# A change to a kernel

A Trainium2 kernel in raw Bass. Each change is traced through the code before it is run; then its result is given, and at the end why.

## The inputs

From the reference program:

~~~python
D_MODEL = 1024
BATCH = 1
SEQ = 512
DEPTH = 2
MIX_WIDTH = 2 * D_MODEL
RET_WIDTH = MIX_WIDTH // 4
SSD_WIDTH = MIX_WIDTH // 2
FOX_WIDTH = MIX_WIDTH // 4
RET_HEAD_DIM = 128
RET_HEADS = RET_WIDTH // RET_HEAD_DIM
SSD_HEAD_DIM = 64
SSD_HEADS = SSD_WIDTH // SSD_HEAD_DIM
SSD_GROUPS = 2
SSD_STATE = 128
CONV_K = 4
CONV_DIM = SSD_WIDTH + 2 * SSD_GROUPS * SSD_STATE
FOX_HEAD_DIM = 64
FOX_HEADS = FOX_WIDTH // FOX_HEAD_DIM
CHUNK = 128
Q_BLOCK = 128
ROPE_BASE = 10000.0
EPS = 1e-6
IN_SIZES = (RET_WIDTH, RET_WIDTH, RET_WIDTH, RET_WIDTH,
            CONV_DIM, SSD_HEADS, SSD_WIDTH,
            FOX_WIDTH, FOX_WIDTH, FOX_WIDTH, FOX_WIDTH,
            FOX_HEADS)
N_IN = sum(IN_SIZES)
IN_OFFSETS = tuple(int(v) for v in np.cumsum(IN_SIZES)[:-1])
D_MIX = D_MODEL
D_FF = 2816
NSA_HEADS = 8
NSA_KV_GROUPS = 2
NSA_HEAD_DIM = 64
NSA_GROUP_SIZE = NSA_HEADS // NSA_KV_GROUPS
NSA_OUT = NSA_HEADS * NSA_HEAD_DIM
NSA_KV_DIM = NSA_KV_GROUPS * NSA_HEAD_DIM
def setup_inputs(seed=0):
    out = dict(first_inputs(seed))
    for name, value in second_inputs(seed + 1).items():
        if name != "x":
            out[name + "_2"] = value
    return out
def setup_inputs(seed=0):
    import zlib
    import numpy as np
    out = dict(_drawn_inputs(seed))
    spreads = {}
    factors = {'norm_g': 5.457,
     'conv_b': 6.82,
     'd_skip': 114.6,
     'ssd_norm_g': 8.0,
     'b_forget': 3.563,
     'final_g': 2.686,
     'cmp_pe_2': 5.096,
     'gla_wa2_2': 3.189,
     'gla_ba_2': 8.0,
     'gla_norm_g_2': 7.535}
    for name, (base, spread) in spreads.items():
        noise = np.random.default_rng([zlib.crc32(name.encode()), seed]).standard_normal(out[name].shape)
        drawn = base * np.exp(spread * noise) if base else spread * noise
        out[name] = __import__('jax').numpy.asarray(drawn.astype(out[name].dtype))
    for name, factor in factors.items():
        out[name] = (out[name] * factor).astype(out[name].dtype)
    return out
~~~

## The kernel

This version passes the check below. Parts that the changes do not touch are left out, as marked.

~~~python
from collections import Counter
from contextlib import ExitStack
import numpy as np
import concourse.bass as bass
from concourse import mybir
from concourse.alu_op_type import AluOpType as ALU
F32 = mybir.dt.float32
F32R = mybir.dt.float32r
I32 = mybir.dt.int32
ACT = mybir.ActivationFunctionType
AX = mybir.AxisListType
P = 128
# ... lines 13 to 15 left out
KD = D // P
# ... lines 17 to 22 left out
EPS = 1e-6
# ... lines 24 to 26 left out
HG = SH // SG
CONV_K = 4
FH, FD = 8, 64
# ... lines 30 to 54 left out
def spread(ap, n):
    return ap.unsqueeze(2).broadcast_to([ap.shape[0], ap.shape[1], n])
def repeat(ap, n):
    return ap.unsqueeze(1).broadcast_to([ap.shape[0], n, ap.shape[1]])
class Stream:
# ... lines 60 to 69 left out
    def split(self, n, columns=0):
# ... lines 71 to 98 left out
def build(nc, dr, out):
    ctx = ExitStack()
    with ctx:
# ... lines 102 to 107 left out
        def sem(name):
            if stages:
                named[name] += 1
                s = stages[-1].stack.enter_context(nc.semaphore(f"{name}_of_{named[name]}"))
                stages[-1].sems.append(s)
                return s
            s = holder[0].enter_context(nc.semaphore(name))
            scope.append(s)
            return s
# ... lines 117 to 140 left out
        PS = ctx.enter_context(nc.psum_tensor("PS", [P, 8, 512], F32))
# ... lines 142 to 148 left out
        X = split3(x_all[:, :], KD)
        XS = xs_all[:, :].rearrange("p (a k t) -> p a k t", a=2, k=KD)
# ... lines 151 to 188 left out
        class Project:
# ... lines 190 to 194 left out
            def feature_major(self, source, ncols, tiles, ktiles=KD):
                u = self.stream.add(source, ktiles * ncols, self.projected, len(self.jobs) + len(tiles))
                first = len(self.jobs)
# ... lines 198 to 200 left out
            def token_major(self, source, ncols):
                u = self.stream.add(source, KD * ncols, self.projected, len(self.jobs) + NT)
                first = len(self.jobs)
# ... lines 204 to 206 left out
            def token_halves(self, sources):
                first = len(self.jobs)
# ... lines 209 to 308 left out
        tokens = lambda a, k: XS[:, a, k, :]
        class Attention:
# ... lines 311 to 344 left out
            def weigh(self, pe, s):
# ... lines 346 to 359 left out
            def exponential(self, act, s):
# ... lines 361 to 364 left out
                act.activation(self.p[:, s % 2, 0:n], self.sm[:, s % 2, 0:n], ACT.Exp,
                               bias=self.nm[:, s:s + 1], scale=-1.0,
                               accum_out=self.rs[:, s:s + 1]).then_inc(self.prob, 1)
            def scalar(self, act):
                for s in range(1, self.steps):
                    self.exponential(act, s)
            def vector(self, dve, finish_gate, finish_tile):
# ... lines 372 to 379 left out
                def copy(s):
                    n = self.width(s)
                    dve.wait_ge(self.turned, s + 1)
                    if s >= 2:
                        dve.wait_ge(self.weighted, s - 1)
                    dve.tensor_copy(self.pt[:, s % 2, 0:n], PS[:, 6 + s % 2, 0:n]).then_inc(self.copied, 1)
# ... lines 386 to 397 left out
        class PairedAttention:
            def __init__(self, name, branches, q, kd, vf, buf):
# ... lines 400 to 406 left out
                self.copied = (self.copied, sem(f"{name}_second_copied"))
# ... lines 408 to 410 left out
            def tiles_of(self, s):
                first = self.before(s)
                return [(first, NT - 1 - s % 3, 0)] if s % 3 < 2 else [(first, 1, 0), (first + 1, 0, 2 * P)]
# ... lines 414 to 429 left out
                last.then_inc(self.scored, 1)
            def turn(self, pe, s, b):
                n = len(self.tiles_of(s))
# ... lines 433 to 438 stand in the diff
                last.then_inc(self.turned, 1)
# ... lines 440 to 446 stand in the diff
                    for t in range(i + 1):
                        for b in range(2):
                            last = pe.matmul(PS[64 * b:64 * b + 64, 6, i * P:(i + 1) * P], self.vf(w, j // 2, t),
# ... lines 450 to 452 left out
            def tensor(self, pe, after):
                for s in range(self.steps):
# ... lines 455 to 458 left out
                    if s >= 1:
                        self.weigh(pe, s - 1)
                    after(s)
                self.weigh(pe, self.steps - 1)
            def exponentials(self, act, s):
                done = 2 * self.before(s)
                for b in range(2):
                    for tile, i, at in self.tiles_of(s):
                        done += 1
                        n = (i + 1) * P
                        act.wait_ge(self.smax, done)
                        act.activation(self.p[:, s % 2, b, at:at + n], self.p[:, s % 2, b, at:at + n], ACT.Exp,
                                       bias=self.nm[:, 2 * tile + b:2 * tile + b + 1], scale=-1.0,
                                       accum_out=self.rs(tile, b)).then_inc(self.prob, 1)
            def scalar(self, act, take):
                def copy(s):
                    n = self.blocks(s) * P
                    act.wait_ge(self.turned, 2 * s + 2)
                    if s >= 2:
                        act.wait_ge(self.weighted, s - 1)
                    act.copy(self.pt[:, s % 2, 1, 0:n], PS[:, 5, 0:n]).then_inc(self.copied[1], 1)
                for s in range(self.steps):
                    if s:
                        self.exponentials(act, s)
                        copy(s - 1)
                    if s >= 2 and (s - 1) % 3 == 0:
                        take(act, (s - 1) // 3 - 1)
                copy(self.steps - 1)
                take(act, self.steps // 3 - 1)
            def vector(self, dve, after):
                def maximum(s):
                    dve.wait_ge(self.scored, s + 1)
                    if s >= 2:
                        dve.wait_ge(self.turned, 2 * (s - 1))
                    for b in range(2):
                        for tile, i, at in self.tiles_of(s):
                            n = (i + 1) * P
                            dve.tensor_tensor_reduce(self.p[:, s % 2, b, at:at + n], PS[:, 2 * (s % 2) + b, at:at + n],
                                                     const("causal")[:, T - n:T], -(HD ** -0.5), 3.0e38, ALU.add, ALU.min,
                                                     self.nm[:, 2 * tile + b:2 * tile + b + 1]).then_inc(self.smax, 1)
                def copy(s):
                    n = self.blocks(s) * P
                    dve.wait_ge(self.turned, 2 * s + 1)
                    if s >= 2:
                        dve.wait_ge(self.weighted, s - 1)
                    dve.tensor_copy(self.pt[:, s % 2, 0, 0:n], PS[:, 4, 0:n]).then_inc(self.copied[0], 1)
                maximum(0)
                for s in range(self.steps):
                    if s + 1 < self.steps:
                        maximum(s + 1)
                    copy(s)
                    after(s)
        COS, SIN = spec[:, C1N:C1N + T], spec[:, C1N + T:C1N + 2 * T]
        first = ExitStack()
# ... lines 513 to 515 left out
        M = split3(m_all[:, :], 16)
# ... lines 517 to 520 left out
        SHIFT, STATS, DELTA, RSTD = 2, 3, 6, 7
# ... lines 522 to 546 left out
        class InputNorm(RmsNorm):
# ... lines 548 to 562 left out
            def root(self, act):
                act.wait_ge(self.spread, 1)
                act.activation(stats[:, 4:8], PS[:, STATS:STATS + NT, 0:1].rearrange("p c o -> p (c o)"), ACT.Sqrt,
                               bias=EPS).then_inc(self.squared, 1)
# ... lines 567 to 608 left out
        class Modulated:
# ... lines 610 to 614 left out
            def vector(self, dve):
                n = self.norm
                dve.wait_ge(n.spread, self.spreads)
                for k in range(KD + 1):
                    if k < KD:
                        dve.scalar_tensor_tensor(self.tile(k), X[:, k, :], amul[:, k:k + 1], PS[:, RSTD, :],
                                                 ALU.mult, ALU.mult).then_inc(n.scaled, 1)
                    if k:
                        dve.wait_ge(n.high, k)
                        dve.scalar_tensor_tensor(XS[:, 1, k - 1, :], self.tile(k - 1), msb[:, k - 1:k],
                                                 XS[:, 0, k - 1, :].bitcast(F32), ALU.add,
                                                 ALU.subtract).then_inc(n.low, 1)
            def scalar(self, act):
                n = self.norm
                for k in range(KD):
                    act.wait_ge(n.scaled, k + 1)
                    act.activation(XS[:, 0, k, :], self.tile(k), ACT.Identity,
                                   bias=msb[:, k:k + 1]).then_inc(n.high, 1)
# ... lines 633 to 636 left out
            def vector(self, dve):
                dve.wait_ge(self.norm.spread, self.spreads)
                for k in range(KD):
                    dve.scalar_tensor_tensor(X[:, k, :], X[:, k, :], par[:, k:k + 1], PS[:, RSTD, :],
                                             ALU.mult, ALU.mult).then_inc(self.norm.scaled, 1)
            def scalar(self, act):
                for k in range(KD):
                    act.wait_ge(self.norm.scaled, k + 1)
                    act.copy(XS[:, 0, k, :], X[:, k, :]).then_inc(self.high, 1)
# ... lines 646 to 707 left out
        def retention(block, l, streams, before, B, free):
# ... lines 709 to 737 left out
            jq, jg, jv = J["rq"], J["rg"], J["rv"]
            nj = J["dtf"]
            @block.sync
            def _(sp):
                sp.wait_ge(*free)
                for n in range(2):
                    sp.dma_start(gate[:, n, 0:UNIT], gate_rows(l, n)).then_inc(s_gl[n], 16)
                stream.send(sp, RAW, 4)
                for n in range(2, NADA - NEARLY):
                    sp.wait_ge(s_gu, 2 * (n - 1))
                    sp.dma_start(gate[:, n % 2, 0:UNIT], gate_rows(l, n)).then_inc(s_gl[n % 2], 16)
                    stream.send(sp, RAW, 4 + n - 1)
                stream.send(sp, RAW, streams.end_r + 2 * SLOTS)
            @block.gpsimd
            def _(pool):
                if not l:
                    pool.wait_ge(stream.low, stream.split(1))
                stream.lower(pool, RAW, WP, streams.end_r + SLOTS)
# ... lines 756 to 880 left out
        def scan_and_attend(block, l, streams, norm, after):
# ... lines 882 to 887 left out
            s_fb = sem("fox_bias_rows_ready")
# ... lines 889 to 944 left out
            Ft = M[0:FH, 6, :]
            ssq, rst = small[:, 480:484], small[:, 484:488]
            jd, jb, jx, jv, jg, jz, jq, jk, je = (J[x] for x in ("dtf", "bc", "xs", "fv", "fg", "z", "fq", "fk", "out"))
# ... lines 948 to 950 left out
            nm, rs, rinv = (xt_[:, 6 * T:6 * T + 32], xt_[:, 6 * T + 32:6 * T + 64],
                            split3(xt_[:, 6 * T + 64:6 * T + 80], 2))
            att = Attention("fox", FH, q, lambda h: k[:, h, :],
# ... lines 954 to 963 left out
            def _(sp):
# ... lines 965 to 981 left out
                for b in range(2):
                    sp.wait_ge(stream.low, stream.split(n - 1 + b))
# ... lines 984 to 986 left out
            def _(pool):
                pool.memset(pre[:, :, 0:3], 0.0).then_inc(s_pad, 1)
                stream.lower(pool, RAW, WP, streams.end_in + SLOTS)
                pool.wait_ge(projected, je)
                pool.wait_ge(s_rn2, 1)
                for k_ in range(12):
                    if k_ >= 4:
                        pool.wait_ge(s_ev, k_ - 3)
                    pool.tensor_copy(xs16[:, k_, :], M[:, k_, :]).then_inc(parts.high, 1)
                pool.wait_ge(att.scored, att.steps)
                for k_ in range(12):
                    pool.wait_ge(parts.high, k_ + 1)
                    pool.tensor_tensor(low16[:, k_, :], M[:, k_, :], xs16[:, k_, :].bitcast(F32),
                                       ALU.subtract).then_inc(parts.low, 1)
                stream.lower(pool, RAW, WP, len(stream.units))
                for b in range(2):
                    after.lower_first(pool, b)
            @block.tensor
            def _(pe):
                if l == 0:
                    proj.run(pe, jd, tokens)
                    proj.run(pe, jb, tokens)
                def turn_rates(pe):
                    pe.wait_ge(evacuated, jb)
                    for c in range(NT):
                        last = pe.transpose(PS[:, 7, c * 24:(c + 1) * 24], dtfT[:, c * P:(c + 1) * P],
# ... lines 1013 to 1019 stand in the diff
                    pe.matmul(PS[:, 4, 64 + c * SH:64 + (c + 1) * SH], ones, aa[:, c, :], start=True, stop=True)
                for c in range(NT):
# ... lines 1022 to 1024 left out
                for c in range(NT):
                    for b in range(c + 1):
                        last = pe.matmul(PS[0:FH, 6, c * P:(c + 1) * P], lg[:, b, 16:24],
                                         triu if b == c else ones, start=(b == 0), stop=(b == c))
                last.then_inc(s_sm, 1)
                proj.run(pe, jx, tokens)
# ... lines 1031 to 1149 left out
            def _(act):
# ... lines 1151 to 1234 left out
                def decays(s):
# ... lines 1236 to 1239 left out
                    for h in range(HG):
                        last = act.activation(seg[:, s % 2, h * P:(h + 1) * P],
                                              rows[:, s % 2, h * P:(h + 1) * P], ACT.Relu,
                                              bias=acum[:, c, g * HG + h:g * HG + h + 1], scale=-1.0)
# ... lines 1244 to 1302 left out
            def _(dve):
# ... lines 1304 to 1355 left out
                def scale_x(c):
                    if c >= 2:
                        dve.wait_ge(s_y, 2 * c - 2)
                    dve.tensor_tensor(split3(xdt[:, c % 2, :], SH), split3(xt[:, c, :], SH),
                                      spread(dtf[:, c, 0:16], SP), ALU.mult).then_inc(s_xd, 1)
                def weigh(s):
# ... lines 1362 to 1365 left out
                    dve.tensor_tensor(v, v, repeat(cb[:, g, c, :], HG), ALU.mult).then_inc(s_we, 1)
# ... lines 1367 to 1373 left out
                def combine(s):
# ... lines 1375 to 1385 left out
                    if c < NT - 1:
# ... lines 1387 to 1390 left out
                        else:
                            sv = split3(St[:, g, :], HG)
                            link(dve.tensor_tensor(sv, sv, spread(eto[:, c, hs], SP), ALU.mult))
                            dve.tensor_tensor(St[:, g, :], St[:, g, :], PS[:, 2 + g, :], ALU.add).then_inc(s_ss2, 1)
                        dve.wait_ge(s_ss2, n + 1)
                for s in range(8):
# ... lines 1397 to 1401 left out
                    weigh(s)
# ... lines 1403 to 1408 left out
                for c in range(NT):
                    dve.wait_ge(s_zm, NT + c + 1)
                    dve.sem_inc(s_yz, 1)
# ... lines 1412 to 1422 stand in the diff
                    dve.wait_ge(att.prob, 2 * FH * (n // 2 + 1))
                    link(dve.reciprocal(rinv[:, n % 2, :], att.of_tile(att.rs, n)))
                    link(dve.tensor_tensor(g, g, spread(rinv[:, n % 2, :], FD), ALU.mult))
                def finish_tile(n):
                    g = split3(fox_g[:, tiles[n], :], FH)
                    dve.wait_ge(att.weighted, 2 * FH * (n // 2 + 1))
                    dve.tensor_tensor(g, g, split3(PS[:, att.bank(tiles[n]), :], FH), ALU.mult).then_inc(att.taken, 1)
                    dve.wait_ge(att.taken, n + 1)
                att.vector(dve, finish_gate, finish_tile)
                dve.wait_ge(parts.low, 12)
                for k_ in range(12, 16):
                    dve.wait_ge(parts.high, k_ + 1)
                    dve.tensor_tensor(low16[:, k_, :], M[:, k_, :], xs16[:, k_, :].bitcast(F32),
                                      ALU.subtract).then_inc(parts.low, 1)
                def next_rows(u):
                    dve.wait_ge(s_nl[u % 3], 16 * (u // 3 + 1))
                    dot_rows(dve, next_ada[:, u % 3, :], scratch, c_row, raw_mod[:, 2 * u:2 * u + 2], s_nu, 2 * u)
                for m in range(KD):
# ... lines 1441 to 1446 left out
                    dve.wait_ge(projected, j + 1)
                    dve.scalar_tensor_tensor(X[:, m, :], PS[:, proj.bank(j), :], mod[:, 16 + m:17 + m], X[:, m, :],
                                             ALU.mult, ALU.add).then_inc(evacuated, 1)
# ... lines 1450 to 1459 stand in the diff
                            modulated(dve, link).then_inc(s_nu, 1)
                dve.wait_ge(projected, je + KD)
                after.round_first(dve, 1)
                norm.invert(dve, link)
            return s_nu, c_row
        NORM_STEPS = ([("scaled", m) for m in range(5)] + [("centred", m) for m in range(3)]
                      + [("scaled", m) for m in range(5, 8)]
                      + [("centred", 3), ("squares", 1), ("squares", 2), ("joined", 3), ("joined", 4), ("squares", 3),
                         ("joined", 5), ("squares", 4), ("joined", 6), ("squares", 5), ("squares", 6),
                         ("copied", 0), ("mean", 0), ("mean", 1), ("mean", 2), ("variance", 0), ("variance", 1), ("inverse", 0),
                         ("shifted", 0), ("shifted", 1)]
                      + [(x, k + 2 * (x == "shifted")) for k in range(KD) for x in ("ready", "shifted")
                         if x == "ready" or k + 2 < KD])
        NORM = {step: n + 1 for n, step in enumerate(NORM_STEPS)}
        SHIFT_SPREAD, MEAN_SUM, SQUARE_SUM, MEAN_SPREAD, INVERSE_SPREAD = range(1, 6)
        class LayerNorm:
            def __init__(self, name, work, banks, got, gain, bias):
                self.sq, self.dsum, self.qsum = work
                self.qb, self.db = banks
                self.got, self.gain, self.bias = got, gain, bias
                (self.spread, self.squared, self.moved, self.high, self.done, self.low) = (sem(f"{name}_{x}") for x in (
                    "sums_and_spreads", "squared_then_root", "vector_steps", "rounded", "tile_done", "split"))
                self.finished = (self.done, KD)
            def spread_shift(self, pe):
                pe.wait_ge(*self.got(1))
                pe.matmul(PS[:, SHIFT, :], of_two.broadcast_to([P, P]), X[:, 0, :], start=True, stop=False)
                pe.matmul(PS[:, SHIFT, :], of_two.broadcast_to([P, P]), X[:, 1, :], start=False,
                          stop=True).then_inc(self.spread, 1)
# ... lines 1488 to 1493 left out
            def first_sums(self, pe):
                pe.wait_ge(self.moved, NORM["joined", 6])
                pe.matmul(PS[:, DELTA, :], of_all.broadcast_to([P, P]), self.dsum, start=True, stop=False)
                self.column(pe, 0, self.dsum)
                pe.wait_ge(self.moved, NORM["squares", 6])
                self.column(pe, 1, self.qsum)
            def last_sums(self, pe, bank, fillers=2):
# ... lines 1501 to 1503 left out
                self.column(pe, 2, X[:, KD - 1, :]).then_inc(self.spread, 1)
                pe.wait_ge(self.squared, KD)
                self.column(pe, 3, self.sq[:, 1, :]).then_inc(self.spread, 1)
                pe.matmul(PS[:, DELTA, :], of_all.broadcast_to([P, P]), X[:, KD - 1, :], start=False,
                          stop=True).then_inc(self.spread, 1)
                keep_busy(pe, bank, 1)
                pe.wait_ge(self.moved, NORM["inverse", 0])
# ... lines 1511 to 1513 left out
                last.then_inc(self.spread, 1)
# ... lines 1515 to 1533 left out
            def gather(self, dve, evacuate, before, behind, scaled=False):
# ... lines 1535 to 1547 left out
                def join(m):
                    d = PS[:, self.db, :]
                    if m == 3:
                        dve.wait_ge(self.moved, NORM["centred", 3])
                        dve.tensor_tensor(d, X[:, 2, :], X[:, 3, :], ALU.add).then_inc(self.moved, 1)
                    else:
                        dve.wait_ge(*self.got(m))
                        dve.wait_ge(self.moved, NORM["joined", m - 1])
                        dve.tensor_tensor(d if m < KD - 2 else self.dsum, d, X[:, m, :],
                                          ALU.add).then_inc(self.moved, 1)
                def tile(m):
                    before(m)
                    dve.wait_ge(self.moved, NORM["scaled", m])
# ... lines 1561 to 1566 left out
                dve.wait_ge(self.spread, SHIFT_SPREAD)
# ... lines 1568 to 1589 left out
                dve.wait_ge(self.spread, MEAN_SUM)
                dve.tensor_copy(var, self.at(0)).then_inc(self.moved, 1)
                dve.wait_ge(self.moved, NORM["copied", 0])
                dve.tensor_tensor(self.at(4), var, self.at(2), ALU.add).then_inc(self.moved, 1)
                dve.tensor_tensor(square, var, self.at(2), ALU.add).then_inc(self.moved, 1)
                dve.wait_ge(self.moved, NORM["mean", 1])
                dve.tensor_tensor(square, square, self.at(4), ALU.mult).then_inc(self.moved, 1)
                dve.wait_ge(self.moved, NORM["mean", 2])
                dve.tensor_tensor(var, self.at(1), square, ALU.subtract).then_inc(self.moved, 1)
                dve.wait_ge(self.moved, NORM["variance", 0])
                dve.wait_ge(self.spread, SQUARE_SUM)
                dve.tensor_tensor(var, var, self.at(3), ALU.add).then_inc(self.moved, 1)
                dve.wait_ge(self.squared, KD + 1)
                dve.reciprocal(columns[:, 8:12], square).then_inc(self.moved, 1)
                dve.wait_ge(self.spread, MEAN_SPREAD)
                self.shift(dve, 0)
# ... lines 1606 to 1611 stand in the diff
                    dve.wait_ge(self.moved, NORM["shifted", k])
                    dve.scalar_tensor_tensor(X[:, k, :], X[:, k, :], self.gain[:, k:k + 1], PS[:, RSTD, :],
                                             ALU.mult, ALU.mult).then_inc(self.moved, 1)
                    if k + 2 < KD:
                        self.shift(dve, k + 2)
            def scalar(self, act, split=True):
                for k in range(KD):
                    act.wait_ge(self.moved, NORM["ready", k])
                    if split:
                        act.activation(XS[:, 0, k, :], X[:, k, :], ACT.Identity,
                                       bias=self.bias[:, k:k + 1]).then_inc(self.high, 1)
                    act.activation(X[:, k, :], X[:, k, :], ACT.Identity,
                                   bias=self.bias[:, k:k + 1]).then_inc(self.done, 1)
            def gpsimd(self, pool):
                for k in range(KD):
                    pool.wait_ge(self.done, k + 1)
                    pool.tensor_tensor(XS[:, 1, k, :], X[:, k, :], XS[:, 0, k, :].bitcast(F32),
                                       ALU.subtract).then_inc(self.low, 1)
        CONV, LATE = 4, 2
# ... lines 1631 to 1641 left out
        def partials_with(u):
            first = 2 * (u - CONV)
            return (first, first + 1) if 0 <= first < PARTIALS else None
        class FeedForward:
# ... lines 1646 to 1701 left out
            def build(self, block, before, after):
# ... lines 1703 to 1805 left out
                def _(pe):
# ... lines 1807 to 1875 left out
                        def run(e, ks):
                            m = 2 * n + e
                            for k in ks:
                                if m == 0 and k in (0, kt - 2, kt - 1):
                                    pe.wait_ge(self.hid_low, KF - 2 + max(0, k - kt + 3))
                                if m == KD - 1 and k == 4:
                                    ln.first_sums(pe)
                                for j, (w, x) in enumerate(passes):
                                    at = (e * kt + k) * P
                                    last = pe.matmul(PS[:, 4 + e, :], final_part(u, w)[:, at:at + P], hid(x, KF - FINAL + k),
                                                     start=(k == j == 0), stop=(k == kt - 1 and j == 2))
                            return last
# ... lines 1888 to 1921 left out
                    for u in range(CONV, NU):
# ... lines 1923 to 1925 left out
                        elif kind == "tile":
                            first = u % 2 == 0
# ... lines 1928 to 2169 left out
        def mixer_streams(l, offset):
# ... lines 2171 to 2177 left out
            J = {}
# ... lines 2179 to 2199 left out
        def mix_tokens(block, l, streams, before, mixing):
# ... lines 2201 to 2204 left out
            M = split3(mixed[:, :], 8)
# ... lines 2206 to 2216 left out
            pct = split3(take(1024), 2)
            vbd = split3(take(512), 2)
# ... lines 2219 to 2221 left out
            rs, cf = (take(64).rearrange("p (w i h) -> p w i h", w=2, i=4) for _ in range(2))
# ... lines 2223 to 2247 left out
            s_at, s_am, s_ds, s_st, s_aw = (nb(x) for x in (
                "scores", "scores_masked", "state_products", "state_ready", "values_weighed"))
            s_s2, s_vr, s_r, s_iv, s_fin = (nb(x) for x in (
                "squared", "square_sums", "rms", "inverse", "tile_done"))
            s_pd, s_pm, s_pw = (sem("pool_" + x) for x in ("pooled", "product", "scaled"))
            s_cs, s_cd, s_ce, s_cn, s_ct, s_ctc, s_co, s_cf = (sem("cmpatt_" + x) for x in (
                "scored", "shifted", "exp", "normed", "turned", "turned_copied", "weighted", "added"))
# ... lines 2255 to 2257 left out
            jc, jg, ja, jv, jk, jq, jw, ju, jr, jo = (J[x] for x in (
# ... lines 2259 to 2261 left out
            att = PairedAttention("nsa_pair", 2, q, kd_,
                                  lambda w, g, t: v[:, t, w * P + g * HD:w * P + (g + 1) * HD],
                                  (pair(0), pair(1), nm, None))
# ... lines 2265 to 2271 stand in the diff
            @block.sync
            def _(sp):
                sp.wait_ge(before.high, 1)
                sp.dma_start(w1.rearrange("p v l e -> p (v l e)"), drl("w_c1")).then_inc(s_mw, 16)
                sp.dma_start(sw, drl("w_small")).then_inc(s_mw, 16)
                stream.send(sp, RAW, 10 + SLOTS)
            @block.gpsimd
            def _(pool):
                before.gpsimd(pool)
                pool.wait_ge(before.low, KD)
                pool.memset(vbd, 0.0).then_inc(s_zero, 1)
# ... lines 2283 to 2297 left out
                for t in range(2):
# ... lines 2299 to 2309 left out
                    pool.tensor_tensor(M[:, 4 + t, :], M[:, 4 + t, :], up[:, t, 16:528],
                                       ALU.subtract).then_inc(s_pd, 1)
                stream.lower(pool, RAW, WP, 10 + SLOTS)
                for n in range(4):
                    k = order[n]
                    pool.wait_ge(parts.high, n + 1)
                    pool.tensor_tensor(XS[:, 1, k, :], M[:, k, :], XS[:, 0, k, :].bitcast(F32),
                                       ALU.subtract).then_inc(parts.low, 1)
            @block.tensor
            def _(pe):
# ... lines 2320 to 2347 left out
                def turn_keys(pe):
# ... lines 2349 to 2353 left out
                def scores(n):
                    if n == 0:
                        pe.wait_ge(s_sc, SCALAR["spread"])
# ... lines 2357 to 2366 left out
                def state_product(c):
# ... lines 2368 to 2374 left out
                def weigh(n):
# ... lines 2376 to 2394 left out
                def compressed_scores(i):
                    if i == 0:
                        pe.wait_ge(evacuated, jq + 4)
# ... lines 2398 to 2406 left out
                def turn_compressed(i):
                    pe.wait_ge(s_cn, i + 1)
                    if i >= 2:
                        pe.wait_ge(s_ctc, i - 1)
                    for g in range(NG):
                        last = pe.transpose(PS[:, 6 + i % 2, g * P:(g + 1) * P], pc[:, i, g * P:(g + 1) * P], ident)
# ... lines 2413 to 2421 stand in the diff
                        for n in ns:
                            f(n)
                    return run
                keep_busy(pe, 4, 2)
                proj.begin(pe, (jc, jc + 1), before)
                proj.run(pe, jg, tokens)
                proj.run(pe, jg + 1, tokens)
                compress(0)
                compress(1)
                proj.run(pe, ja, tokens)
                proj.run(pe, jv, tokens)
                gate_logits(pe)
                proj.run(pe, jv + 1, tokens)
                turn_gates(pe)
                proj.run(pe, jv + 2, tokens)
                proj.run(pe, jv + 3, tokens)
# ... lines 2438 to 2449 stand in the diff
                proj.run(pe, ju + 1, tokens)
                proj.run(pe, jr, tokens, {4: each(turn_compressed, 0)})
                proj.run(pe, jr + 1, tokens, {0: each(turn_compressed, 1), 4: each(turn_compressed, 2)})
                pe.wait_ge(evacuated, jo)
                pe.wait_ge(s_iv, 4)
                for s in range(2):
                    att.score(pe, s)
# ... lines 2457 to 2470 left out
                def after(s):
                    if s in (3, 6):
                        t = s // 3 - 1
                        pe.wait_ge(s_pd, t + 1)
                        if t == 0:
                            pe.wait_ge(s_cf, NT)
# ... lines 2477 to 2489 left out
            def _(act):
# ... lines 2491 to 2582 left out
                for t in range(2):
                    act.wait_ge(s_vr, t + 1)
                    act.activation(sg[t], PS[:, 4 + t, :], ACT.Sqrt, bias=EPS).then_inc(s_r, 1)
                evacuate(jr)
                for i in range(2):
                    act.wait_ge(s_ct, i + 1)
                    act.copy(pct[:, :, i * P:(i + 1) * P], split3(PS[:, 6 + i % 2, 0:256], 2)).then_inc(s_ctc, 1)
                evacuate(jr + 1)
                for i in range(2, 4):
                    act.wait_ge(s_ct, i + 1)
                    act.copy(pct[:, :, i * P:(i + 1) * P], split3(PS[:, 6 + i % 2, 0:256], 2)).then_inc(s_ctc, 1)
                    if i == 2:
                        proj.after(jo - 1, act)
# ... lines 2596 to 2602 stand in the diff
                    if w:
                        act.wait_ge(s_os, j + 1)
                    elif j == 0:
                        act.wait_ge(s_pd, 2)
                    act.copy(ow[:, j, :], PS[:, 6, :]).then_inc(att.taken, 1)
                    if n < 2:
                        act.wait_ge(s_pm, n + 1)
                        act.activation(M[:, 4 + n, :], PS[:, 7, :], ACT.Copy,
                                       scale=p2("pool_s")[:, n:n + 1]).then_inc(s_pw, 1)
                    if 0 < n < 5:
# ... lines 2613 to 2616 left out
                        act.copy(XS[:, 0, k, :], M[:, k, :]).then_inc(parts.high, 1)
                att.scalar(act, take_output)
                for j in range(4):
                    act.wait_ge(s_oe, j + 1)
                    act.copy(XS[:, 0, j, :], M[:, j, :]).then_inc(parts.high, 1)
            @block.vector
            def _(dve):
# ... lines 2624 to 2649 left out
                dve.tensor_tensor(split3(mag, NGC), spread(b3[:, :, GC - 1], GC), b3, ALU.subtract).then_inc(s_dv, 1)
# ... lines 2651 to 2746 left out
            def output(block, after):
                first = jo
# ... lines 2749 to 2751 left out
                def _(sp):
                    n = len(stream.units)
                    stream.send(sp, RAW, n)
                    for b in range(2):
                        sp.wait_ge(stream.low, stream.split(n - 1 + b))
                        after.load_first(sp, b)
                @block.gpsimd
                def _(pool):
                    stream.lower(pool, RAW, WP, len(stream.units))
                    for b in range(2):
                        after.lower_first(pool, b)
                @block.tensor
                def _(pe):
                    for m in range(2, KD):
                        proj.run(pe, first + m, tokens, {KD - 1: ln.first_sums} if m == KD - 1 else None)
                        if m == 2:
                            ln.spread_shift(pe)
                    ln.last_sums(pe, first % 2)
                @block.scalar
                def _(act):
                    proj.after(first + 1, act)
                    ln.square(act, {3: lambda act: proj.after(first + 3, act)})
                @block.vector
                def _(dve):
                    def evacuate(m):
                        j = first + m
                        dve.wait_ge(projected, j + 1)
                        dve.tensor_tensor(X[:, m, :], PS[:, proj.bank(j), :], X[:, m, :], ALU.add).then_inc(evacuated, 1)
                    def prepare(m, b):
                        if m == KD - 1:
                            dve.wait_ge(projected, first + 6 + 2 * b)
                            after.round_first(dve, b)
                    ln.gather(dve, evacuate, lambda m: prepare(m, 0), lambda m: prepare(m, 1))
# ... lines 2785 to 2799 left out
            def _(sp):
                sp.dma_start(B.c_row, dr["c_row"]).then_inc(s_c, 16)
                sp.dma_start(cst[:, :], dr["c0"]).then_inc(s_in, 16)
                for u in (0, 2):
                    sp.dma_start(ring[:, u, :], ada_rows(0, u)).then_inc(s_nl[u], 16)
                stream.send(sp, RAW, 1)
                for u in range(4, NEARLY):
                    sp.wait_ge(s_nu, 2 * (u - 3))
                    sp.dma_start(ring[:, u % 4, :], ada_rows(0, u)).then_inc(s_nl[u % 4], 16)
                    if u == 4:
                        sp.dma_start(par[:, 0:P1N], of_layer("par1", 0)).then_inc(s_par, 16)
                sp.dma_start(spec[:, 0:C1N], dr["c1"]).then_inc(s_c1, 16)
                stream.send(sp, RAW, SLOTS)
                sp.wait_ge(s_c1, 16)
            @block.tensor
            def _(pe):
                pe.wait_ge(s_in, 32)
                norm.sums(pe, B.squares)
            @block.scalar
            def _(act):
                act.dma_start(posi, dr["pos"]).then_inc(s_in, 16)
                act.dma_start(ring[:, 1, :], ada_rows(0, 1)).then_inc(s_nl[1], 16)
                act.dma_start(x_all[:, :], dr["x"]).then_inc(s_x, 16)
                act.dma_start(ring[:, 3, :], ada_rows(0, 3)).then_inc(s_nl[3], 16)
                act.wait_ge(s_c, 16)
                act.activation(B.c_row, B.c_row, ACT.Silu).then_inc(s_cr, 1)
                act.wait_ge(s_red, 1)
                act.activation(SIN, r, ACT.Sin).then_inc(s_sin, 1)
                act.activation(COS, r2, ACT.Sin).then_inc(s_sin, 1)
                act.wait_ge(s_x, 16)
                norm.square(act, B.squares)
                stream.round(act, act.copy, RAW, WP, 1)
                norm.root(act)
                stream.round(act, act.copy, RAW, WP, SLOTS)
# ... lines 2834 to 2874 left out
                def _(sp):
                    clear_retired(sp)
        own = [Scope()]
# ... lines 2878 to 2881 left out
        norm = under(own[0], InputNorm, "input_norm")
# ... lines 2883 to 2888 left out
        norm = under(own[2], GatheredNorm, "first_norm")
# ... lines 2890 to 2897 left out
        norm = under(own[4], GatheredNorm, "second_norm")
        ffn = under(own[4], FeedForward, 0, 0, 0, under(own[4], sem, "parameters2_loaded"))
# ... lines 2900 to 2905 left out
        norm = FinalNorm(norm, 2)
# ... lines 2907 to 2912 left out
            def _(sp):
                clear_retired(sp)
# ... lines 2915 to 2917 left out
        def scope_of_streams(l):
            own = Scope()
# ... lines 2920 to 2928 left out
                def _(sp):
                    sp.dma_start(heads[:, :], dr["heads"]).then_inc(s_heads, 16)
                    sp.wait_ge(s_heads, 16)
# ... lines 2932 to 2936 left out
        for l in range(DEPTH):
            held.append(mixer_scope)
            last = l + 1 == DEPTH
            with nc.Block() as block:
# ... lines 2941 to 2952 left out
                    mixer_scope, streams = scope_of_streams(l + 1)
                    with scope_of_segment():
                        norm = ffn.build(block, norm, MixerFirst(streams[0]))
# ... lines 2956 to 2967 stand in the diff
                            sp.wait_ge(norm.done, k + 1)
                            sp.dma_start(out[:, k * T:(k + 1) * T], X[:, k, :]).then_inc(s_out, 16)
                        sp.wait_ge(s_out, 16 * KD)
# ... lines 2971 to 3018 left out
def layout(a):
    def units(w, cols, n):
        L, K, _ = w.shape
# ... lines 3022 to 3065 left out
    both = lambda i, j: np.stack([gate[:, i:j], up[:, i:j]], axis=3).reshape(2 * DEPTH, j - i, P, 2 * D)
# ... lines 3067 to 3102 left out
~~~

## The check

Each version is built for the chip and then run in the instruction-level simulator with its race detector on. The run must end, and the outputs must be finite and agree with the reference within bounds. A version can fail by a data race, a semaphore race, a deadlock, NaN or inf, wrong values, a read of memory that it has not written, or a refusal by the build. The simulator fills memory that was never written with NaN and refuses most reads of bytes that still belong to an earlier tile.

## Change 1, to the kernel above

~~~diff
--- before.py
+++ after.py
@@ -433,6 +433,8 @@
                 pe.wait_ge(self.prob, 2 * self.before(s) + (b + 1) * n)
                 if s >= 1:
                     pe.wait_ge(self.copied[b], s)
+                else:
+                    pe.wait_ge(self.emptied, b + 1)
                 for t in range(self.blocks(s)):
                     last = pe.transpose(PS[:, 4 + b, t * P:(t + 1) * P],
                                         self.p[:, s % 2, b, t * P:(t + 1) * P], ident)
@@ -440,7 +442,9 @@
             def weigh(self, pe, s):
                 pe.wait_ge(self.copied[0], s + 1)
                 pe.wait_ge(self.copied[1], s + 1)
-                if s % 3 == 0 and s:
+                if s == 0:
+                    pe.wait_ge(self.emptied, 3)
+                elif s % 3 == 0:
                     pe.wait_ge(self.taken, s // 3)
                 for tile, i, at in self.tiles_of(s):
                     w, j, _ = self.place(tile)
@@ -1013,7 +1017,7 @@
                                             ident[0:24, 0:24])
                     last.then_inc(s_dt, 1)
                 for j in range(jb + 1, jx):
-                    proj.run(pe, j, tokens, {3: turn_rates} if j == jb + 1 else None)
+                    proj.run(pe, j, tokens, {6: turn_rates} if j == jb + 1 else None)
                 pe.wait_ge(s_a, 1)
                 for c in range(NT):
                     pe.matmul(PS[:, 4, c * SH:(c + 1) * SH], triu, aa[:, c, :], start=True, stop=True)
@@ -1412,11 +1416,11 @@
                 dve.wait_ge(s_aug, 32)
                 dve.tensor_scalar(q[96:104, :, :], repeat(Ft, FH), FD ** 0.5, None,
                                   ALU.mult).then_inc(s_fb, 1)
-                dve.tensor_copy(k[64:72, :, :], repeat(Ft, FH)).then_inc(s_fb, 1)
                 dve.wait_ge(s_r2, 1)
                 link(dve.reciprocal(rst, rst))
                 for c in range(NT):
                     dve.tensor_scalar(xt[:, c, :], xt[:, c, :], rst[:, c:c + 1], None, ALU.mult).then_inc(s_yn, 1)
+                dve.tensor_copy(k[64:72, :, :], repeat(Ft, FH)).then_inc(s_fb, 1)
                 tiles = (NT - 1, 0, NT - 2, 1)
                 def finish_gate(n):
                     g = split3(fox_g[:, tiles[n], :], FH)
@@ -1450,10 +1454,10 @@
                     if 2 <= m < KD - 1:
                         norm.add_squares(dve, m - 1)
                     if nxt and m < KD - 1:
-                        if m == 0:
+                        if m == 1:
                             dve.wait_ge(s_ns, 1)
-                            next_rows(0)
-                        next_rows(m + 1)
+                        for u in ((), (0,), (1, 2), (3,), (4,), (5,), (6, 7))[m]:
+                            next_rows(u)
                         if m == KD - 2:
                             dve.wait_ge(s_nu, 2 * NEARLY)
                             dve.wait_ge(s_par, 16)
@@ -1606,6 +1610,29 @@
                 self.shift(dve, 1)
             def shift(self, dve, k):
                 dve.tensor_tensor(X[:, k, :], X[:, k, :], PS[:, DELTA, :], ALU.subtract).then_inc(self.moved, 1)
+            def last_vector(self, dve, own, aside):
+                dve.wait_ge(self.spread, INVERSE_SPREAD)
+                first = NORM["shifted", 1]
+                for k in range(KD):
+                    if k < own:
+                        dve.wait_ge(self.moved, first - 1 + k if k < 2 else first + 2 * (k - 1))
+                    else:
+                        dve.wait_ge(aside, k - own + 1)
+                    dve.scalar_tensor_tensor(X[:, k, :], X[:, k, :], self.gain[:, k:k + 1], PS[:, RSTD, :],
+                                             ALU.mult, ALU.mult).then_inc(self.moved, 1)
+                    if k + 2 < own:
+                        self.shift(dve, k + 2)
+            def last_scalar(self, act, own, mean, copied):
+                act.wait_ge(self.spread, MEAN_SPREAD)
+                act.copy(mean, PS[:, DELTA, :]).then_inc(copied, 1)
+                for k in range(KD):
+                    act.wait_ge(self.moved, NORM["shifted", 1] + k + 1 + min(k, own - 2))
+                    act.activation(X[:, k, :], X[:, k, :], ACT.Identity,
+                                   bias=self.bias[:, k:k + 1]).then_inc(self.done, 1)
+            def last_gpsimd(self, pool, own, mean, copied, aside):
+                pool.wait_ge(copied, 1)
+                for k in range(own, KD):
+                    pool.tensor_tensor(X[:, k, :], X[:, k, :], mean, ALU.subtract).then_inc(aside, 1)
             def vector(self, dve):
                 dve.wait_ge(self.spread, INVERSE_SPREAD)
                 for k in range(KD):
@@ -2265,7 +2292,7 @@
             def row_sum(s, h):
                 w, j, i = att.place(s)
                 return rs[:, w, i, 2 * j + h:2 * j + h + 1]
-            att.rs = row_sum
+            att.rs, att.emptied = row_sum, s_cf
             factor = lambda w, j: (7, 2, 3, 4)[j] if w else 7
             parts = MixedParts()
             order = (4, 5, 6, 7, 0, 1, 2, 3)
@@ -2413,9 +2440,9 @@
                     last.then_inc(s_ct, 1)
                 def weigh_compressed(j):
                     pe.wait_ge(s_ctc, NT)
-                    if j >= 2:
-                        pe.wait_ge(s_cf, j - 1)
-                    pe.matmul(PS[:, 6 + j % 2, :], vbd[:, j // 2, (j % 2) * P:(j % 2 + 1) * P], pct[:, j // 2, :],
+                    if j < 2:
+                        pe.wait_ge(s_r, j + 1)
+                    pe.matmul(PS[:, 4 + j, :], vbd[:, j // 2, (j % 2) * P:(j % 2 + 1) * P], pct[:, j // 2, :],
                               start=True, stop=True).then_inc(s_co, 1)
                 def each(f, *ns):
                     def run(pe):
@@ -2438,12 +2465,12 @@
                 compress_again(pe)
                 proj.run(pe, jk, tokens)
                 proj.run(pe, jk + 1, tokens)
-                proj.run(pe, jq, tokens, {2: turn_keys, 5: each(scores, 0, 1)})
-                proj.run(pe, jq + 1, tokens, {0: each(state_product, 0, 1), 3: each(weigh, 0), 6: each(scores, 2)})
-                proj.run(pe, jq + 2, tokens, {0: each(state_product, 2, 3), 4: each(weigh, 1), 6: each(scores, 3)})
-                proj.run(pe, jq + 3, tokens, {0: each(state_product, 4, 5), 4: each(weigh, 2)})
-                proj.run(pe, jw, tokens, {0: each(state_product, 6), 4: each(weigh, 3)})
-                proj.run(pe, jw + 1, tokens, {0: each(compressed_scores, 0)})
+                proj.run(pe, jq, tokens, {5: turn_keys})
+                proj.run(pe, jq + 1, tokens, {2: each(scores, 0, 1), 6: each(state_product, 0, 1)})
+                proj.run(pe, jq + 2, tokens, {1: each(weigh, 0), 3: each(scores, 2), 6: each(state_product, 2, 3)})
+                proj.run(pe, jq + 3, tokens, {1: each(weigh, 1), 3: each(scores, 3), 6: each(state_product, 4, 5)})
+                proj.run(pe, jw, tokens, {1: each(weigh, 2), 5: each(state_product, 6)})
+                proj.run(pe, jw + 1, tokens, {0: each(weigh, 3), 4: each(compressed_scores, 0)})
                 proj.run(pe, jw + 2, tokens, {4: each(compressed_scores, 1)})
                 proj.run(pe, jw + 3, tokens, {4: each(compressed_scores, 2)})
                 proj.run(pe, ju, tokens, {2: each(compressed_scores, 3), 5: square_sums})
@@ -2596,7 +2623,7 @@
                 att.exponentials(act, 0)
                 for j in range(4):
                     act.wait_ge(s_co, j + 1)
-                    act.copy(M[:, j, :], PS[:, 6 + j % 2, :]).then_inc(s_cf, 1)
+                    act.copy(M[:, j, :], PS[:, 4 + j, :]).then_inc(s_cf, 1)
                 def take_output(act, n):
                     w, j = divmod(n, 4)
                     act.wait_ge(att.weighted, 3 * (n + 1))
@@ -2956,12 +2983,17 @@
                 else:
                     with scope_of_segment():
                         norm = ffn.build(block, norm, None)
+                        mean_copied, shifted_aside = sem("last_mean_copied"), sem("last_tiles_shifted")
+                    own = 5
                     @block.vector
                     def _(dve):
-                        norm.vector(dve)
+                        norm.last_vector(dve, own, shifted_aside)
                     @block.scalar
                     def _(act):
-                        norm.scalar(act, split=False)
+                        norm.last_scalar(act, own, norm.dsum, mean_copied)
+                    @block.gpsimd
+                    def _(pool):
+                        norm.last_gpsimd(pool, own, norm.dsum, mean_copied, shifted_aside)
                     @block.sync
                     def _(sp):
                         for k in range(KD):
~~~

### Trace

1. Inventory in diff order.
   - `PairedAttention.turn`: at `s == 0` waits `emptied >= b + 1`; banks 4 and 5.
   - `PairedAttention.weigh`: at `s == 0` waits `emptied >= 3`; bank 6.
   - Mixer PE: `turn_rates` at k=6 instead of k=3; bank 7.
   - Mixer DVE: the copy of `Ft` into `k[64:72]` moves behind the four `s_yn` increments; `Ft` is `M[0:FH, 6, :]`.
   - Gate rows: `next_rows` re-dealt over m; `s_ns`, `s_nu`, `s_nl`.
   - `last_vector`, `last_scalar`, `last_gpsimd`: new; bank `DELTA`, `X`, `moved`, `spread`, two new semaphores.
   - `att.emptied = s_cf`.
   - `weigh_compressed`: banks 4 to 7 instead of 6 and 7; waits on `s_r`.
   - NSA interleave: callbacks shifted in `jq` to `jw + 1`.
   - ACT copies read `PS[:, 4 + j]`.
   - Final block: `own = 5`, `mean` is `norm.dsum`, a Pool part added.

2. Is the attribute `emptied` present when used? `att.rs, att.emptied = row_sum, s_cf` follows both the construction and the creation of `s_cf`, and precedes the engine blocks. The printed code makes only one PairedAttention. The name resolves.

3. Do the new compressed banks collide with old contents? j=0 writes bank 4 after `s_r >= 1`, j=1 writes bank 5 after `s_r >= 2`. The ACT `Sqrt` reads `PS[:, 4 + t, :]` and raises `s_r` at its completion. j=2 and j=3 write banks 6 and 7 after `s_ctc >= 4`, when ACT has copied all four `turn_compressed` results out of them. Paired scores use `2 * (s % 2) + b`, banks 0 to 3.

4. Are banks 4 to 7 released before the attention reuses them? `s_cf` becomes 1, 2, 3, 4 as ACT copies banks 4, 5, 6, 7. `turn(0, 0)` needs 1, `turn(0, 1)` needs 2, `weigh(0)` needs 3, and the pooled product at s=3 waits `s_cf >= NT`. Each bank matches its count. On ACT, `att.exponentials(act, 0)` comes before the copies and depends on scores, not on `turn`, so the new waits make no visible cycle. The calls of `weigh_compressed` are in left-out lines.

5. Interleave: is the PE order among callbacks altered? Old and new both give turn_keys, scores 0 and 1, state 0 and 1, weigh 0, scores 2, state 2 and 3, weigh 1, scores 3, state 4 and 5, weigh 2, state 6, weigh 3, compressed 0. Only their place among projections moves, for example weigh 0 from `jq + 1` to `jq + 2`. The evacuators' order is left out; no printed line makes a cycle. `turn_rates` still waits `evacuated, jb`, and sits later in the same job.

6. Gate rows: m=0 none, m=1 u=0, m=2 u=1,2, m=3 u=3, m=4 u=4, m=5 u=5, m=6 u=6,7. That is 8 rows in ascending order, as before (old m=0 did 0 and 1, up to 7 at m=6). `s_ns` is awaited at m=1, before the first row. The total at `s_nu >= 2 * NEARLY` is unchanged.

7. The moved copy. Before, DVE read `Ft` for `k` and only then raised `s_yn`. Now the order is q rows, wait `s_r2`, reciprocal, four `tensor_scalar(...)` on `xt` with `.then_inc(s_yn, 1)`, and then `dve.tensor_copy(k[64:72, :, :], repeat(Ft, FH))`. Who next writes `M[0:8, 6, :]`? The Pool reads tiles 0 to 11: `if k_ >= 4: pool.wait_ge(s_ev, k_ - 3)` and `pool.tensor_copy(xs16[:, k_, :], M[:, k_, :])`. Tiles 4 to 11 are therefore evacuated tiles announced by `s_ev`, eight tiles for the SSD width of 1024, and tile 6 is announced by `s_ev >= 3`. The normalised SSD output is `xt`, whose readiness is `s_yn`. So `M[:, 6, :]` is overwritten with turned `xt` after `s_yn` reaches 4.

8. Which engine overwrites it? The printed Pool part does not raise `s_ev`. DVE after the moved copy goes into `att.vector`, whose printed parts write `pt` and gates, and then works on tiles 12 to 15. That leaves ACT as the likely evacuator, fed by PE transposes; those lines are left out. If so, the chain is `s_yn` 4, PE turn, ACT write of tile 6, and the moved copy's completion is not in it.

9. Could `s_fb >= 2` close it? It counts the q copy and the k copy. Rows 64:72 of `k` and 96:104 of `q` are attention operands, so its natural waiter is the first fox score on PE. If PE turned `xt` only after that wait, the read would be ordered. But the move delays `s_fb` and advances `s_yn`, which gains only if the turns precede the scores needing `k`. The deciding waits are left out; the old order gave this protection through `s_yn` itself, and the new order no longer does.

10. Size of the window: the copy moves 8 × 512 = 4096 fp32 per partition, at two elements per cycle about 2.2 µs and at one about 4.3 µs. It starts when the fourth `s_yn` fires. Three tiles of transposes and evacuations may land in a similar time, so an early overwrite would also spoil the bias rows; unordered access is met first.

11. Final norm counts, with first = NORM["shifted", 1]. DVE increments are k0 +1, shift2 +2, k1 +3, shift3 +4, k2 +5, shift4 +6, k3 +7, k4 +8, k5 to k7 +9 to +11. DVE waits for k=2, 3, 4 are +2, +4, +6. ACT waits for k=0, 3, 4, 7 are +1, +7, +8, +11. All agree. Pool raises `aside` 1 to 3 for tiles 5 to 7, and DVE waits `k - own + 1`.

12. Is `dsum` free for the mean? PE reads it in `first_sums`, before the later PE increment that ACT awaits as `MEAN_SPREAD`. MATMULs complete in program order, so the reads are over. Pool takes only SBUF operands, which is legal.

13. Bank `DELTA`: at `MEAN_SPREAD` DVE runs `shift(0)`, reading `PS[:, DELTA, :]`, while ACT runs `act.copy(mean, PS[:, DELTA, :])` under the same wait. Nothing orders the two. The Trainium skill's PSUM page says two different engines on one bank and quadrant collide, reads against reads included, returning wrong data. Whether the simulator's detector reports two reads is not shown, but on the chip's rule this is a bank conflict.

14. Weighing. The banks 4 to 7 rework, counts and gate rows hold. Two unordered pairs remain: the moved read of `Ft` against the overwrite of `M[:, 6, :]` after `s_yn`, which comes first in the run and rests partly on left-out waits, and the simultaneous ACT and DVE reads of `DELTA`. Both would show as a data race. A pass needs something that orders the overwrite after the moved copy, such as a PE wait on `s_fb` ahead of the turns, and a detector that ignores read pairs. The forecast is a data race, most likely on `M[0:8, 6, :]`.

Verdict before the run: it fails with a data race (chance of passing: 30 in 100).

### Result

The version failed with a data race.

~~~text
PsumBankConflict: PSUM bank conflict (core 0): Activation READ(PS) and the earlier DVE READ(PS) both use PSUM bank 6, partitions 0-31, and nothing orders them: the earlier instruction is DVE instruction #2704 and engine Activation is only synchronized with DVE instructions through #2701.
Prior Instruction I-31161 : DVE TensorTensor out=[dt.float32@x_all_set+512:[[4096, 128], [1, 512]]] in=[dt.float32@x_all_set+512:[[4096, 128], [1, 512]], dt.float32@PS_set+3072:[[4096, 128], [1, 512]]] op=AluOpType.subtract  update:S[ffn1_norm_vector_steps_of_2]++1
Current Instruction I-31187 : ACT TensorCopy wait:S[ffn1_norm_sums_and_spreads_of_2]>=4 out=[dt.float32@ffn1_buffers2_set+1024:[[6144, 128], [1, 512]]] in=[dt.float32@PS_set+3072:[[4096, 128], [1, 512]]]  update:S[last_mean_copied_of_1]++1
~~~

## Trying a fix

Step 13 found it. PS_set+3072 is bank 6, `DELTA`; DVE #2704, writing x_all_set+512, is `self.shift(dve, 1)`, unordered with ACT's `act.copy(mean, ...)`. The copy must follow `NORM["shifted", 1]`, and DVE's `shift(2)` to `shift(4)` must follow `copied`, which only Pool awaits.

~~~diff
--- before.py
+++ after.py
@@ -1611,6 +1611,7 @@
             def shift(self, dve, k):
                 dve.tensor_tensor(X[:, k, :], X[:, k, :], PS[:, DELTA, :], ALU.subtract).then_inc(self.moved, 1)
-            def last_vector(self, dve, own, aside):
+            def last_vector(self, dve, own, copied, aside):
                 dve.wait_ge(self.spread, INVERSE_SPREAD)
+                dve.wait_ge(copied, 1)
                 first = NORM["shifted", 1]
                 for k in range(KD):
@@ -1625,4 +1626,5 @@
             def last_scalar(self, act, own, mean, copied):
                 act.wait_ge(self.spread, MEAN_SPREAD)
+                act.wait_ge(self.moved, NORM["shifted", 1])
                 act.copy(mean, PS[:, DELTA, :]).then_inc(copied, 1)
                 for k in range(KD):
@@ -2988,5 +2990,5 @@
                     @block.vector
                     def _(dve):
-                        norm.last_vector(dve, own, shifted_aside)
+                        norm.last_vector(dve, own, mean_copied, shifted_aside)
                     @block.scalar
                     def _(act):
~~~

Both sides of the ACT read are now ordered: shifts 0 and 1 finish before it, shifts 2 to 4 start after it. DVE reaches `NORM["shifted", 1]` without needing `copied`, so the two waits form no cycle, and no count changes. The run stopped in the final normalisation, so the mixer had probably passed; a later hidden fault in the last block remains the risk. Chance of passing: 88 in 100.

The patched version passed the check.

The run confirms that the two waits order ACT's read of `DELTA` against all DVE's shifts; it was not run on a chip. The patch cures the fault, keeps the split with Pool, and gives up the overlap with shifts 0 and 1. The cause's two "must follow" are too strong: each shift has only to be ordered with the copy, on either side, and `dve.wait_ge(copied, 1)` before `shift(0)`, without ACT's new wait, would do that too. Tile 0's product reads `RSTD`, so the patch's DVE wait could stand just before `shift(2)`.

## Why change 1 failed

The deciding rule is in the message, and the Trainium skill's PSUM page agrees: two engines may not access one bank and quadrant together, reads against reads included. Before the change no ACT read joined the shifts: ACT's operations in `scalar` touch only SBUF, after `NORM["ready", k]`. By the page, overlapping reads on a chip raise `PSUM_COLLISION` and return wrong data; not run here.

The trace in hindsight. Right outcome, but the cause ranked first was wrong. Step 13 holds the real one; it quoted `shift(0)`, which the code supports, while the message names `shift(1)`. Step 14 is false in "most likely on `M[0:8, 6, :]`" and in "Two unordered pairs remain": the patched version keeps the moved copy of `Ft` and passed, so only the `DELTA` pair is shown. Step 13's doubt whether the detector counts two reads is settled: it does. Whether PE waits on `s_fb` ahead of the turns, as step 14 suggests, stays open: those lines are left out. Steps 7 to 10 rested on left-out turns and evacuation; since the patched version passed, step 8's chain lacks a link or names the wrong writer, and which of the two is not printed. Recounted, steps 3 to 6 and 11 hold.

To carry over. When a change gives an engine an access to a PSUM bank and quadrant that another engine also accesses, look for waits that order the two, in either direction; two reads conflict as well.
